# A change to a kernel

A Trainium2 kernel in Tile for eight cores. Each change is traced through the code before it is run; then its result is given, and at the end why.

## The inputs

From the reference program:

~~~python
D_MODEL = 1024
BATCH = 1
SEQ = 256
DEPTH = 2
GRID_W = 64
CTX_LEN = 256
N_MIXERS = 2
EPS = 1e-6
NA_HEADS = 16
NA_HEAD_DIM = D_MODEL // NA_HEADS
WIN_H = 8
WIN_W = 16
HG_HEADS = 8
HG_EXPAND = 128
HG_FDIM = HG_HEADS * HG_EXPAND
HG_HEAD_V = D_MODEL // HG_HEADS
CHUNK = 64
D_FF = -(-(8 * D_MODEL) // (3 * 256)) * 256
N_NA_LAYERS = (DEPTH + 1) // 2
N_HG_LAYERS = DEPTH // 2
kernel_name = 'hybrid_na_hgrn2_dit_block'
_drawn_inputs = setup_float32
def setup_float32(seed: int = 0) -> dict:
    key = jax.random.key(0)
    ks = jax.random.split(key, 20)
    f32 = jnp.float32
    def w(k, shape, fan_in):
        return jax.random.normal(k, shape, f32) * fan_in ** -0.5
    def gain(k, shape):
        return 1.0 + 0.02 * jax.random.normal(k, shape, f32)
    return {
        'x': jax.random.normal(ks[0], (BATCH, SEQ, D_MODEL), f32),
        'c': jax.random.normal(ks[1], (BATCH, D_MODEL), f32),
        'ctx': jax.random.normal(ks[2], (BATCH, CTX_LEN, D_MODEL), f32),
        'c_ctx': jax.random.normal(ks[3], (D_MODEL,), f32),
        'ada_w': w(ks[4], (DEPTH, D_MODEL, 6 * D_MODEL), D_MODEL),
        'ada_b': 0.02 * jax.random.normal(ks[5], (DEPTH, 6 * D_MODEL), f32),
        'norm1_g': gain(ks[6], (DEPTH, D_MODEL)),
        'norm2_g': gain(ks[7], (DEPTH, D_MODEL)),
        'na_w_qkv': w(ks[8], (N_NA_LAYERS, D_MODEL, 3 * D_MODEL), D_MODEL),
        'na_w_o': w(ks[9], (N_NA_LAYERS, D_MODEL, D_MODEL), D_MODEL),
        'na_q_gain': gain(ks[10], (N_NA_LAYERS, NA_HEAD_DIM)),
        'na_k_gain': gain(ks[11], (N_NA_LAYERS, NA_HEAD_DIM)),
        'na_rpb': 0.2 * jax.random.normal(ks[12], (N_NA_LAYERS, NA_HEADS, 2 * WIN_H - 1, 2 * WIN_W - 1), f32),
        'hg_w_in': w(ks[13], (N_HG_LAYERS, D_MODEL, 3 * HG_FDIM + 2 * D_MODEL), D_MODEL),
        'hg_lower': 0.5 * jax.random.normal(ks[14], (DEPTH, 2, HG_FDIM), f32),
        'hg_norm_g': gain(ks[15], (N_HG_LAYERS, HG_HEAD_V)),
        'hg_w_o': w(ks[16], (N_HG_LAYERS, D_MODEL, D_MODEL), D_MODEL),
        'ffn_w_in': w(ks[17], (DEPTH, D_MODEL, 2 * D_FF), D_MODEL),
        'ffn_w_out': w(ks[18], (DEPTH, D_FF, D_MODEL), D_FF),
    }
def setup_float32(seed=0):
    import zlib
    import numpy as np
    out = dict(_drawn_inputs(seed))
    spreads = {}
    factors = {'norm1_g': 6.269,
     'norm2_g': 2.964,
     'na_q_gain': 8.0,
     'na_k_gain': 8.0,
     'na_rpb': 7.759,
     'hg_lower': 5.12,
     'hg_norm_g': 7.36}
    for name, (base, spread) in spreads.items():
        noise = np.random.default_rng([zlib.crc32(name.encode()), seed]).standard_normal(out[name].shape)
        drawn = base * np.exp(spread * noise) if base else spread * noise
        out[name] = jnp.asarray(drawn.astype(out[name].dtype))
    for name, factor in factors.items():
        out[name] = (out[name] * factor).astype(out[name].dtype)
    return out
def setup_inputs():
    return {k: jnp.asarray(v).astype(jnp.bfloat16) for k, v in setup_float32(0).items()}
~~~

## The kernel

This version passes the check below. Parts that the changes do not touch are left out, as marked.

~~~python
import numpy as np
import ml_dtypes
from concourse import mybir
import concourse.bass as bass
BF = mybir.dt.bfloat16
F16 = mybir.dt.float16
F32 = mybir.dt.float32
I32 = mybir.dt.int32
U16 = mybir.dt.uint16
ACT = mybir.ActivationFunctionType
ALU = mybir.AluOpType
AX = mybir.AxisListType.X
G8 = [list(range(8))]
C8 = ("core_a", "core_b", "hbm")
D = 1024
T = 256
FF = 352
FFT = ((0, 128), (128, 128), (256, 96))
EPS = 1e-6
NEG = -30000.0
def input_shard_spec():
    return {
        "c": (None, C8),
        "c_ctx": (C8,),
        "ada_w": (None, C8, None),
        "norm2_g": (None, C8),
        "na_w_o": (None, None, C8),
        "na_rpb": (None, C8, None, None),
        "hg_lower": (None, None, C8),
        "hg_w_o": (None, None, C8),
        "ffn_w_out": (None, C8, None),
    }
def _consts():
# ... lines 34 to 38 left out
    lo = np.clip(qc - 8, 0, 48)[:, None]
    valid = ((kc[None] >= lo) & (kc[None] < lo + 16)).astype(float)
    neg = (1 - valid) * NEG
    small = np.concatenate([ident, heads, valid, neg, flip], 1).astype(ml_dtypes.bfloat16)
    t = np.arange(128)
    lev = [np.eye(128)]
    for l in range(7):
        same = (t[:, None] >> (l + 1)) == (t[None] >> (l + 1))
        lev.append(same & ((t[:, None] >> l) != (t[None] >> l)))
    lev = np.concatenate([m.astype(float) for m in lev], 1).astype(ml_dtypes.bfloat16)
    return small, lev
def kernel(tc, ins, outs):
    nc = tc.nc
    V, S, P, PE, SY = nc.vector, nc.scalar, nc.gpsimd, nc.tensor, nc.sync
    def full(h):
        return h[tuple(slice(None) for _ in h.shape)]
# ... lines 55 to 59 left out
    import contextlib
    with contextlib.ExitStack() as es:
        cp = es.enter_context(tc.sbuf_pool(name="persist", bufs=1))
        wk = es.enter_context(tc.sbuf_pool(name="work", bufs=2))
        pp = es.enter_context(tc.psum_pool(name="psum", bufs=1))
        tiles = {}
        def T1(shape, dt, name):
            if name not in tiles:
                tiles[name] = cp.tile(shape, dt, name=name)
            return tiles[name]
        def psum(shape, tag, bufs, dt=F32):
            return pp.tile(shape, dt, name=tag, tag=tag, bufs=bufs)
        def mm(shape=(128, 512)):
            return psum(list(shape), "mm", 4)
        def ms(shape=(128, 512)):
            return psum(list(shape), "ms", 2)
        def warm(n, cols=512):
            for _ in range(n):
                PE.matmul(wps[:, 0:cols], lhsT=wsrc[:, 0:128], rhs=wsrc[:, 0:cols], start=True, stop=True)
        def table(func):
            S.activation(dact[:], wsrc[:, 0:1], func)
        def W(shape, dt, tag, bufs=2):
            return wk.tile(shape, dt, name=tag, tag=tag, bufs=bufs)
        wsrc = T1([128, 512], BF, "wsrc")
        V.memset(wsrc[:], 0.0)
        wps = psum([128, 512], "wps", 1)
        dact = T1([128, 1], F32, "dact")
        es.enter_context(tc.manual_schedule(engines={e.engine for e in (PE, V, S, SY)}))
        pidp = P.partition_id()
        chain = []
        def wload(dst, src):
            d = SY.dma_start(out=dst, in_=src)
            if len(chain) >= 3:
                tc.add_manual_dep(d.ins, chain[-3].ins.name, mybir.DependencyInfo(mybir.DependencyClass.Sync, mybir.DependencyReason.DATA), reason="pace")
            chain.append(d)
        rowa = T1([32, 128], BF, "rowa")
        rowb = T1([32, 128], BF, "rowb")
        cst = T1([128, 512], BF, "cst")
        ada = T1([128, 6144], BF, "ada")
        ada0, ada0b = ada[:, 0:2048], ada[:, 2048:6144]
        ada1 = T1([128, 6144], BF, "ada1")
        hh_all = T1([128, 7168], BF, "hh_all")
        wf = hh_all[:, 0:6144].bitcast(F16).rearrange("p (s k j n) -> p s k j n", s=2, k=8, j=3)
        whg = hh_all[:, 0:5120].rearrange("p (k j n) -> p k j n", k=8, j=5)
        wo1 = hh_all[:, 5120:6144].rearrange("p (k n) -> p k n", k=8)
        lev = hh_all[:, 6144:7168].rearrange("p (l t) -> p l t", l=8)
        xin4 = T1([128, 4, D], BF, "xin")
        xin = [[xin4[:, 2 * s + j] for j in range(2)] for s in range(2)]
        recv = [xin4[:, 2 * s:2 * s + 2].rearrange("p a (b t) -> p (a b) t", t=T) for s in range(2)]
        S.dma_start(out=rowa[0:1, :], in_=ins["c"])
        S.dma_start(out=rowa[1:2, :], in_=ins["c_ctx"].rearrange("(o n) -> o n", o=1))
        SY.dma_start(out=cst[:], in_=small_dr[:, :])
        SY.dma_start(out=ada0, in_=ins["ada_w"][0][:, 0:2048])
# ... lines 113 to 115 left out
        wqkv = T1([128, 8, 3, 128], BF, "wqkv")
        def load_qkv(j):
            return SY.dma_start(out=wqkv[:, :, j], in_=ins["na_w_qkv"][0].rearrange("(k p) n -> p k n", p=128)[:, :, bass.ds(pid * 128 + j * D, 128)])
        load_qkv(1)
        SY.dma_start(out=rowa[2:18, :], in_=ins["ada_b"][0:1, 0:2 * D].rearrange("o (m n) -> (o m) n", n=128))
        SY.dma_start(out=rowa[18:26, :], in_=ins["norm1_g"][0:1, :].rearrange("o (m n) -> (o m) n", n=128))
        ident = cst[:, 0:128]
        heads = cst[:, 128:256]
        valid = cst[:, 256:320]
        negm = cst[:, 320:384]
        flip = cst[:, 384:512]
        ones_b = T1([128, 128], BF, "ones_b")
        V.memset(ones_b[:], 1.0)
        ident_f = T1([128, 128], F32, "ident_f")
        V.tensor_copy(out=ident_f[:], in_=ident)
        names = iter(range(100))
        def exchange(dst, src, repeat=None, rearrange=None):
            with tc.collective(replica_groups=G8, shared_outs=[dst[:]], sems=1, stream="x%d" % next(names)) as cc:
                (recv,) = cc.sems
                inc = cc.remote_dma_broadcast_einops(dst[:], src[:], remote_sem=recv, repeat=repeat, rearrange=rearrange)
                cc.wait_inc(recv, inc, acquire=[dst[:]])
# ... lines 137 to 143 left out
        V.tensor_copy(out=cs[:, 0], in_=cf[:])
        V.tensor_tensor(out=cs[:, 1], in0=cf[:], in1=cs[:, 0], op=ALU.subtract)
        def mod_products(ada, n):
            mp = mm([128, n, 2, 2])
            for j in range(n):
                PE.matmul(mp[:, j], lhsT=ada[:, 128 * j:128 * j + 128], rhs=cs[:].rearrange("p e v -> p (e v)"), start=True, stop=True)
            return mp
# ... lines 151 to 153 left out
        V.tensor_copy(out=mAs[:], in_=mp[:, :, 1])
        c = V.tensor_tensor(out=mAs[:], in0=mAs[:], in1=mp[:, :, 0], op=ALU.add)
        chain.extend([c, c, c])
        mAr = T1([128, 8, 32], F32, "mAr")
        exchange(mAr, mAs[:].rearrange("p m v -> p (m v)"), repeat="R p f -> S p R f")
# ... lines 159 to 164 left out
        def transpose_x(s, k2, dve):
            xp = (mm if s else ms)([128, 2, T])
            for e in range(2):
                k = 2 * k2 + e
                for j in range(2):
                    PE.matmul(xp[:, e, 128 * j:128 * j + 128], lhsT=xin[s][j][:, 128 * k:128 * k + 128], rhs=ident, start=True, stop=True)
            if dve:
                V.tensor_copy(out=xT[s][:, 2 * k2:2 * k2 + 2], in_=xp[:])
            else:
                S.copy(out=xT[s][:, 2 * k2:2 * k2 + 2], in_=xp[:])
        def token_sum(s, j):
            S.activation(junk[:], xin[s][j], ACT.Square, accum_out=ssx[:, s, j:j + 1])
        token_sum(1, 0)
        for k2 in range(4):
            transpose_x(1, k2, k2 % 2 == 0)
        vpa = ms()
        PE.matmul(vpa[:, 0:26], lhsT=rowa[0:26, :], rhs=cst[0:26, 0:26], start=True, stop=True)
        cola = T1([128, 26], F32, "cola")
        V.tensor_copy(out=cola[:], in_=vpa[:, 0:26])
        token_sum(1, 1)
        mA = T1([128, 16, 2], F32, "mA")
        V.tensor_reduce(out=mA[:].rearrange("p m v -> p (m v)"), in_=mAr[:].rearrange("p r f -> p f r"), axis=AX, op=ALU.add)
        V.tensor_tensor(out=mA[:], in0=mA[:], in1=cola[:, 2:18].unsqueeze(2).to_broadcast([128, 16, 2]), op=ALU.add)
        aA = T1([128, 8, 2], F32, "aA")
        V.scalar_tensor_tensor(aA[:], mA[:, 8:16], 1.0, cola[:, 18:26].unsqueeze(2).to_broadcast([128, 8, 2]), op0=ALU.add, op1=ALU.mult)
        sh = T1([128, 8, 2, 2], BF, "sh")
        V.tensor_copy(out=sh[:, :, :, 0], in_=mA[:, 0:8])
        V.tensor_tensor(out=sh[:, :, :, 1], in0=mA[:, 0:8], in1=sh[:, :, :, 0], op=ALU.subtract)
        for j in (0, 2):
            chain.append(load_qkv(j))
        SY.dma_start(out=rowb[7:19, :], in_=ins["ada_b"].rearrange("i (m n) -> (i m) n", n=D)[:, bass.ds(pid * 128, 128)])
        SY.dma_start(out=rowb[19:20, :], in_=ins["norm1_g"][1:2, bass.ds(pid * 128, 128)])
        SY.dma_start(out=rowb[0:2, :], in_=ins["norm2_g"])
        SY.dma_start(out=rowb[2:6, :], in_=ins["hg_lower"].rearrange("a b n -> (a b) n"))
        SY.dma_start(out=rowb[6:7, :], in_=ins["hg_norm_g"])
        for i, nm in ((20, "na_q_gain"), (21, "na_k_gain")):
            src = bass.AP(tensor=ins[nm].tensor, offset=ins[nm].offset, ap=[[64, 1], [0, 2], [1, 64]])
            SY.dma_start(out=rowb[i:i + 1, :].rearrange("o (a b) -> o a b", a=2), in_=src)
        braw = T1([128, 2, 6, 64], BF, "braw")
        rpb = ins["na_rpb"]
        for h in range(2):
            for hf in range(2):
                src = bass.AP(tensor=rpb.tensor, offset=rpb.offset + h * 465 + (5 - hf) * 31 + 15 - 63,
                              ap=[[1, 64], [31, 6], [1, 64]])
                SY.dma_start(out=braw[64 * hf:64 * hf + 64, h], in_=src)
        for j in range(2):
            wload(ada0b[:, 2048 * j:2048 * j + 2048], ins["ada_w"][0][:, 2048 + 2048 * j:4096 + 2048 * j])
        for j in range(3):
            wload(ada1[:, 2048 * j:2048 * j + 2048], ins["ada_w"][1][:, 2048 * j:2048 * j + 2048])
        wo = T1([128, 8, 128], BF, "wo")
        wload(wo[:], ins["na_w_o"][0].rearrange("(k p) n -> p k n", p=128))
        def load_ffn(i, win, wout):
            for kh in range(2):
                for j in range(2):
                    wload(win[:, 4 * kh:4 * kh + 4, j],
                          ins["ffn_w_in"][i].rearrange("(k p) n -> p k n", p=128)[:, 4 * kh:4 * kh + 4, bass.ds(pid * FF + j * 8 * FF, FF)])
            wload(wout[:, 0:2], ins["ffn_w_out"][i][0:256, :].rearrange("(t p) n -> p t n", p=128))
            wload(wout[0:96, 2], ins["ffn_w_out"][i][256:352, :])
        win0 = T1([128, 8, 2, FF], BF, "win")
        wout0 = T1([128, 3, D], BF, "wout")
        load_ffn(0, win0, wout0)
        win1 = ada[:, 0:8 * 2 * FF].rearrange("p (k j n) -> p k j n", k=8, j=2)
        wout1 = wqkv[:].rearrange("p k j n -> p (k j n)").rearrange("p (t n) -> p t n", t=3)
        X = [T1([128, T], F32, "X0"), T1([128, T], F32, "X1")]
        def fold(E, s, j):
            for k in range(8):
                if E is S:
                    S.mul(out=wf[:, s, k, j], in_=wqkv[:, k, j], mul=aA[:, k, s:s + 1])
                else:
                    E.tensor_scalar(wf[:, s, k, j], wqkv[:, k, j], aA[:, k, s:s + 1], None, op0=ALU.mult)
                yield
        def finish(gen):
            while True:
                try:
                    next(gen)
                except StopIteration as e:
                    return e.value
        def weave(a, b):
            live = [a, b, b]
            while live:
                for g in list(live):
                    if g in live:
                        try:
                            next(g)
                        except StopIteration:
                            live = [x for x in live if x is not g]
        def rsqrt_small(x, n, tag):
            return finish(rsqrt_steps(x, n, tag))
        def rsqrt_steps(x, n, tag):
            yi = W([128, n], I32, tag + "i")
            V.tensor_single_scalar(yi[:], x.bitcast(I32), 1, op=ALU.logical_shift_right)
            yield
            V.tensor_scalar(yi[:], yi[:], -1.0, float(0x5F3759DF), op0=ALU.mult, op1=ALU.add)
            yield
            y = yi[:].bitcast(F32)
            for it in range(2):
                t = W([128, n], F32, tag + "t", 3)
                V.scalar_tensor_tensor(t[:], y, -0.5, y, op0=ALU.mult, op1=ALU.mult)
                yield
                V.tensor_tensor(out=t[:], in0=t[:], in1=x, op=ALU.mult)
                yield
                y2 = W([128, n], F32, tag + "y", 4)
                V.scalar_tensor_tensor(y2[:], t[:], 1.5, y, op0=ALU.add, op1=ALU.mult)
                yield
                y = y2[:]
            return y
        def hilo(r, n, tag):
            rh = W([128, 2, n], BF, tag)
            V.tensor_copy(out=rh[:, 0], in_=r)
            V.tensor_tensor(out=rh[:, 1], in0=r, in1=rh[:, 0], op=ALU.subtract)
            return rh
        def rstd_cols(ss, n, m=2, src=None):
            return finish(rstd_steps(ss, n, m, src))
        def rstd_steps(ss, n, m=2, src=None):
            if n:
                V.tensor_scalar(ss, ss if src is None else src, 1.0 / n, EPS, op0=ALU.mult, op1=ALU.add)
                yield
            r = yield from rsqrt_steps(ss, m, "nw%d" % m)
            return r, hilo(r, m, "rh%d" % m)
        def spread(rh, o=0, sbuf=True):
            rb = ms()
            for j in range(2):
                for e in range(2):
                    PE.matmul(rb[:, 128 * j:128 * j + 128], lhsT=rh[:, e, o + j:o + j + 1].to_broadcast([128, 128]), rhs=ident, start=(e == 0), stop=(e == 1))
            if not sbuf:
                return rb
            rbc = W([128, T], F32, "rbc", 3)
            S.copy(out=rbc[:], in_=rb[:, 0:T])
            return rbc
        PW = 262
        def gather_send(s, a, sh, name):
            return gather_out(gather_prep(s, a, sh), name)
        def gather_prep(s, a, sh):
            payu = W([128, PW], U16, "pay")
            pay = payu[:].bitcast(BF)
            sq = W([128, T], BF, "sq")
            S.activation(sq[:], X[s][:], ACT.Square)
            V.tensor_scalar(pay[:, 0:T], X[s][:], a[:, s:s + 1], None, op0=ALU.mult)
            V.tensor_copy(out=pay[:, T:T + 1], in_=sh)
            V.memset(pay[:, T + 1:T + 2], 0.0)
            return payu, pay, sq
        def gather_out(prep, name):
            payu, pay, sq = prep
            sp = ms()
            for j in range(2):
                PE.matmul(sp[:, j:j + 1], lhsT=sq[:, 128 * j:128 * j + 128], rhs=ones_b[:, 0:1], start=True, stop=True)
            V.tensor_scalar(pay[:, T + 2:T + 6].bitcast(F32), sp[:, 0:2], 1.0 / D, EPS / 8, op0=ALU.mult, op1=ALU.add)
            evu = T1([128, 8, PW], U16, name)
            exchange(evu, payu, repeat="R p f -> S p R f")
            return evu[:].bitcast(BF)
        def gather_stats(ev):
            return finish(gather_steps(ev))
        def gather_steps(ev):
            ss = W([128, 2], F32, "ss")
            V.tensor_reduce(out=ss[:], in_=ev[:, :, T + 2:T + 6].bitcast(F32).rearrange("p r j -> p j r"), axis=AX, op=ALU.add)
            yield
            return (yield from rstd_steps(ss[:], None))
        def proj(ev, w, m=128):
            ps = mm()
            for k in range(8):
                PE.matmul(ps[:m, 0:T + 1], lhsT=w(k), rhs=ev[:, k, 0:T + 1], start=(k == 0), stop=(k == 7))
            return ps
        def proj_v(ev, w, ps=None):
            ps = mm([128, 3, 128]) if ps is None else ps
            for k in range(8):
                PE.matmul(ps[:, 2], lhsT=ev[:, k, T:T + 1].to_broadcast([128, 128]), rhs=w(k), start=(k == 0), stop=(k == 7))
            for j in range(2):
                for k in range(8):
                    PE.matmul(ps[:, j], lhsT=ev[:, k, 128 * j:128 * j + 128], rhs=w(k), start=(k == 0), stop=(k == 7))
            return ps
        def take_v(ps, rstd, dst):
            bv = W([128, 128], F32, "bv")
            S.copy(out=bv[:], in_=ps[:, 2])
            for j in range(2):
                V.scalar_tensor_tensor(dst[:, j], ps[:, j], rstd[:, j:j + 1], bv[:], op0=ALU.mult, op1=ALU.add)
        def scaled(ps, rbc, m=128, tag="tsc", bufs=3):
            t = W([128, T], F32, tag, bufs)
            V.tensor_tensor(out=t[:m], in0=ps[:m, 0:T], in1=rbc[:m], op=ALU.mult)
            b = W([128, 1], F32, tag + "b", bufs)
            V.tensor_copy(out=b[:m], in_=ps[:m, T:T + 1])
            return t, b
        def mod_send(mp, m, name):
            snd = T1([128, 8, m, 2], F32, name + "_s")
            V.tensor_copy(out=snd[:], in_=mp[:, :, 1].rearrange("p (m s) v -> p s m v", s=8))
            V.tensor_tensor(out=snd[:], in0=snd[:], in1=mp[:, :, 0].rearrange("p (m s) v -> p s m v", s=8), op=ALU.add)
            rcv = T1([128, 8, m * 2], F32, name + "_r")
            exchange(rcv, snd[:].rearrange("p s m v -> p s (m v)"), rearrange="R p S f -> S p R f")
            return rcv
        def mod_take(rcv, m, name, bias):
            md = T1([128, m, 2], F32, name)
            V.tensor_reduce(out=md[:].rearrange("p m v -> p (m v)"), in_=rcv[:].rearrange("p r f -> p f r"), axis=AX, op=ALU.add)
            V.tensor_tensor(out=md[:], in0=md[:], in1=bias.unsqueeze(2).to_broadcast([128, m, 2]), op=ALU.add)
            return md
        def amul(sc, g, name):
            a = T1([128, 2], F32, name)
            V.tensor_scalar(a[:], sc, 1.0, g, op0=ALU.add, op1=ALU.mult)
            return a
        bias = T1([128, 2, 6, 64], BF, "bias")
        colb = T1([128, 22], F32, "colb")
        nrm2 = [colb[:, 0:1], colb[:, 1:2]]
        hgn = colb[:, 6:7]
        gq = T1([128, 1], F32, "gq")
        qT = [T1([128, T], F16, "qT%d" % s) for s in range(2)]
        kT = T1([128, 2, T], F16, "kT")
        vv = T1([128, 4, 128], BF, "vv")
        heads2 = cst[:, 128:256:64]
        got = []
        def token_rstd():
            got.append((yield from rstd_steps(ssx[:].rearrange("p s j -> p (s j)"), D, 4)))
        def qk_mm(s, which):
            ps = mm()
            for k in range(8):
                PE.matmul(ps[:, 0:T], lhsT=wf[:, s, k, which], rhs=xT[s][:, k], start=(k == 0), stop=(k == 7))
            return ps
        def qk_bias(which, ps):
            for k in range(8):
                PE.matmul(ps[:, T:T + 4], lhsT=wqkv[:, k, which], rhs=sh[:, k].rearrange("p s e -> p (s e)"), start=(k == 0), stop=(k == 7))
            b = W([128, 2], F32, "bqk", 2)
            V.tensor_reduce(out=b[:], in_=ps[:, T:T + 4].rearrange("p (s e) -> p s e", e=2), axis=AX, op=ALU.add)
            return b
        def v_mm(s, ps):
            for k in range(8):
                PE.matmul(ps[:, 2], lhsT=sh[:, k, s, 0:1].to_broadcast([128, 128]), rhs=wqkv[:, k, 2], start=(k == 0), stop=(k == 7))
            for j in range(2):
                for k in range(8):
                    PE.matmul(ps[:, j], lhsT=xT[s][:, k, 128 * j:128 * j + 128], rhs=wf[:, s, k, 2], start=(k == 0), stop=(k == 7))
            return ps
        def qk_sq(s, which, ps, rbc):
            t = W([128, T], F32, "tqk%d" % which, 2)
            V.tensor_tensor(out=t[:], in0=ps[:, 0:T], in1=rbc[:], op=ALU.mult)
            b = bqk[which][:, s:s + 1]
            sq = W([128, T], BF, "qsq", 4)
            S.activation(sq[:], t[:], ACT.Square, bias=b)
            return t, b, sq
        def qk_stats(sqs):
            st = ms([128, 2, 2, 2, 2])
            for s in range(2):
                for which in range(2):
                    for j in range(2):
                        PE.matmul(st[:, s, which, j], lhsT=sqs[s][which][2][:, 128 * j:128 * j + 128], rhs=heads2, start=True, stop=True)
            ss = W([128, 16], F32, "ss16", 1)
            V.tensor_scalar(ss[:], st[:].rearrange("p s w j h -> p (s w j h)"), 1.0 / 64, EPS, op0=ALU.mult, op1=ALU.add)
            return hilo(rsqrt_small(ss[:], 16, "n16"), 16, "rh16")
        def qk_wide(s, rh):
            rw = W([128, 2, 8, 64], BF, "rw8")
            V.tensor_copy(out=rw[:, 0], in_=rh[:, 0, 8 * s:8 * s + 8].unsqueeze(2).to_broadcast([128, 8, 64]))
            S.copy(out=rw[:, 1], in_=rh[:, 1, 8 * s:8 * s + 8].unsqueeze(2).to_broadcast([128, 8, 64]))
            return rw
        def qk_spread(rw):
            rb = ms([128, 2, T])
            for which in (1, 0):
                for j in range(2):
                    c = 4 * which + 2 * j
                    for e in range(2):
                        PE.matmul(rb[:, which, 128 * j:128 * j + 128], lhsT=rw[:, e, c:c + 2].rearrange("p h f -> p (h f)"), rhs=ident, start=(e == 0), stop=(e == 1))
            return rb
        def qk_norm(sqs, rbs, s, which):
            t, b, _ = sqs[s][which]
            if which:
                V.scalar_tensor_tensor(kT[:, s], t[:], b, rbs[s][:, 1], op0=ALU.add, op1=ALU.mult)
            else:
                V.tensor_tensor(out=qT[s][:], in0=t[:], in1=rbs[s][:, 0], op=ALU.mult)
        def q_gain(s):
            t, b, _ = sqs[s][0]
            V.tensor_scalar(t[:], t[:], b, gq[:], op0=ALU.add, op1=ALU.mult)
        def folds(*items):
            for it in items:
                yield from fold(*it)
        finish(fold(V, 1, 1))
        k1 = qk_mm(1, 1)
        bk = qk_bias(1, k1)
        finish(fold(V, 0, 1))
        token_sum(0, 0)
        for k2 in range(4):
            transpose_x(0, k2, k2 == 1)
            if k2 == 1:
                token_sum(0, 1)
        for s in (1, 0):
            P.tensor_copy(out=X[s][:], in_=xT[s][:, bass.ds(pidp, 1), :].rearrange("p o t -> p (o t)"))
        k0 = qk_mm(0, 1)
        weave(token_rstd(), folds((V, 1, 0), (V, 0, 0)))
        rx, rhx = got[0]
        rstds = [rx[:, 0:2], rx[:, 2:4]]
        q1 = qk_mm(1, 0)
        bq = qk_bias(0, q1)
        bqk = (bq, bk)
        rbc1 = spread(rhx, 2)
        rbc0 = spread(rhx, 0)
        q0 = qk_mm(0, 0)
        vpb = ms()
        PE.matmul(vpb[:, 0:22], lhsT=rowb[0:22, :], rhs=cst[0:22, 0:22], start=True, stop=True)
        V.tensor_copy(out=colb[:], in_=vpb[:, 0:22])
        V.tensor_scalar(gq[:], colb[:, 20:21], colb[:, 21:22], 0.125, op0=ALU.mult, op1=ALU.mult)
        finish(fold(S, 1, 2))
        finish(fold(P, 0, 2))
        P.tensor_tensor(out=bias[:], in0=braw[:], in1=valid.unsqueeze(1).unsqueeze(1).to_broadcast([128, 2, 6, 64]), op=ALU.mult)
        P.tensor_tensor(out=bias[:], in0=bias[:], in1=negm.unsqueeze(1).unsqueeze(1).to_broadcast([128, 2, 6, 64]), op=ALU.add)
        sk1 = qk_sq(1, 1, k1, rbc1)
        sk0 = qk_sq(0, 1, k0, rbc0)
        sq1 = qk_sq(1, 0, q1, rbc1)
        sq0 = qk_sq(0, 0, q0, rbc0)
        v1 = v_mm(1, psum([128, 2, T], "oT", 1)[:].rearrange("p s t -> p (s t)")[:, 0:384].rearrange("p (j t) -> p j t", j=3))
        sqs = ((sq0, sk0), (sq1, sk1))
        v0 = v_mm(0, mm([128, 3, 128]))
        rh = qk_stats(sqs)
        warm(8)
        q_gain(0)
        q_gain(1)
        take_v(v1, rstds[1], vv[:, 2:4])
        take_v(v0, rstds[0], vv[:, 0:2])
        rw1, rw0 = qk_wide(1, rh), qk_wide(0, rh)
        rb1, rb0 = qk_spread(rw1), qk_spread(rw0)
        rbs = (rb0, rb1)
        warm(3)
        qk_norm(sqs, rbs, 1, 1)
        qk_norm(sqs, rbs, 0, 1)
        qk_norm(sqs, rbs, 0, 0)
        oT = psum([128, 2, T], "oT", 1)
        def att_scores(u):
            s, h, i = u
            hs = slice(64 * h, 64 * h + 64)
            k0, nk = (0, 512) if s == 0 else (256, 256)
            sc = mm()
            keys = kT[hs].rearrange("p s t -> p (s t)")[:, k0:k0 + nk]
            PE.matmul(sc[:, 0:nk], lhsT=qT[s][hs, 128 * i:128 * i + 128], rhs=keys, start=True, stop=(s == 1))
            if s == 0:
                PE.matmul(sc[:, 0:T], lhsT=flip, rhs=bias[:, h, 2 - 2 * i:6 - 2 * i].rearrange("p d c -> p (d c)"), start=False, stop=True)
            return sc
        def att_exp(u, sc):
            nk = 512 if u[0] == 0 else 256
            mx = W([128, 1], F32, "mx", 4)
            V.tensor_reduce(out=mx[:], in_=sc[:, 0:nk], axis=AX, op=ALU.max, negate=True)
            pr = W([128, 512], BF, "pr", 3)
            sm = W([128, 1], F32, "sm", 4)
            S.activation(pr[:, 0:nk], sc[:, 0:nk], ACT.Exp, bias=mx[:], accum_out=sm[:])
            return pr, sm
        def att_transpose(u, st):
            pr, sm = st
            nt = 4 if u[0] == 0 else 2
            V.reciprocal(out=sm[:], in_=sm[:])
            dg = W([128, 128], BF, "dgb", 3)
            V.tensor_scalar(dg[:], ident, sm[:], None, op0=ALU.mult)
            pt = ms()
            for n in range(nt):
                PE.matmul(pt[:, 128 * n:128 * n + 128], lhsT=pr[:, 128 * n:128 * n + 128], rhs=dg[:], start=True, stop=True)
            pts = W([128, 512], BF, "pts", 3)
            S.copy(out=pts[:, 0:128 * nt], in_=pt[:, 0:128 * nt])
            return pts
        def att_out(u, pts):
            s, h, i = u
            hs = slice(64 * h, 64 * h + 64)
            kts = (0, 1, 2, 3) if s == 0 else (2, 3)
            for n, kt in enumerate(kts):
                PE.matmul(oT[hs, s, 128 * i:128 * i + 128], lhsT=vv[:, kt, hs], rhs=pts[:, 128 * n:128 * n + 128],
                          start=(n == 0), stop=(n == len(kts) - 1))
        def o_send(s, name):
            ob = W([128, T], BF, "ob")
            V.tensor_copy(out=ob[:], in_=oT[:, s])
            ev = T1([128, 8, T], BF, name)
            exchange(ev, ob, repeat="R p f -> S p R f")
            return ev
        def residual(s, ev, w, g):
            ps = mm()
            for k in range(8):
                PE.matmul(ps[:, 0:T], lhsT=w(k), rhs=ev[:, k], start=(k == 0), stop=(k == 7))
            V.scalar_tensor_tensor(X[s][:], ps[:, 0:T], g, X[s][:], op0=ALU.mult, op1=ALU.add)
        units = [(s, h, i) for s in range(2) for h in range(2) for i in range(2)]
        sts, pts, evo = {}, {}, {}
# ... lines 533 to 561 left out
        class Ffn:
            def __init__(self, s, ev, win, wout):
                self.s, self.ev, self.win, self.wout = s, ev, win, wout
                self.act = W([128, 3, T], BF, "act")
            def stats(self):
                ss = W([128, 2], F32, "ss")
                c = V.tensor_reduce(out=ss[:], in_=self.ev[:, :, T + 2:T + 6].bitcast(F32).rearrange("p r j -> p j r"), axis=AX, op=ALU.add)
                self.rh = rstd_cols(ss[:], None)[1]
                return c
            def half(self, t, j):
                o, m = FFT[t]
                return proj(self.ev, lambda k: self.win[:, k, j, o:o + m], m)
            def pre_a(self, t, ps):
                m = FFT[t][1]
                ta, ba = scaled(ps, self.rbc, m)
                sa = W([128, T], F32, "sa")
                S.activation(sa[:m], ta[:m], ACT.Silu, bias=ba[:m])
                return sa
            def pre_u(self, t, ps):
                return scaled(ps, self.rbc, FFT[t][1], "tsu", 2)
            def post(self, t, sa, u):
                m = FFT[t][1]
                V.scalar_tensor_tensor(self.act[:m, t], u[0][:m], u[1][:m], sa[:m], op0=ALU.add, op1=ALU.mult)
            def up01(self, pa=None):
                p0 = [pa or self.half(0, 0), self.half(0, 1)]
                p1 = [self.half(1, 0)]
                self.rbc = spread(self.rh)
                p1.append(self.half(1, 1))
                s0 = self.pre_a(0, p0[0]), self.pre_u(0, p0[1])
                s1 = self.pre_a(1, p1[0])
                self.post(0, *s0)
                return s1, self.pre_u(1, p1[1])
            def up2(self, s1, between=None, halves=False):
# ... lines 595 to 608 left out
                for j in range(2):
                    js = slice(128 * j, 128 * j + 128)
                    V.tensor_tensor(out=tu[:m, js], in0=pu[:m, js], in1=self.rbc[:m, js], op=ALU.mult)
                    V.scalar_tensor_tensor(self.act[:m, 2, js], tu[:m, js], bu[:m], sa[:m, js], op0=ALU.add, op1=ALU.mult)
            def down(self):
                snd = W([128, 8, T], BF, "snd")
                pss = [mm([128, 2, T]) for _ in range(4)]
                def part(q, e, t):
                    m = FFT[t][1]
                    o = 128 * (2 * q + e)
                    PE.matmul(pss[q][:, e], lhsT=self.wout[:m, t, o:o + 128], rhs=self.act[:m, t], start=(t == 0), stop=(t == 2))
# ... lines 620 to 622 left out
                for q in range(4):
                    part(q, 0, 2)
                    for t in range(3):
                        part(q, 1, t)
                    (V.tensor_copy if q % 2 else S.copy)(out=snd[:, 2 * q:2 * q + 2], in_=pss[q][:])
                exchange(recv[self.s], snd, rearrange="R p S f -> S p R f")
            def down_half(self, j):
                js = slice(128 * j, 128 * j + 128)
                snd = W([128, 8, 128], BF, "sndh")
                for b in range(2):
                    ps = mm([128, 4, 128])
                    for i in range(4):
                        o = 128 * (4 * b + i)
                        for t, (_, m) in enumerate(FFT):
                            PE.matmul(ps[:, i], lhsT=self.wout[:m, t, o:o + 128], rhs=self.act[:m, t, js], start=(t == 0), stop=(t == 2))
                    (V.tensor_copy if b else S.copy)(out=snd[:, 4 * b:4 * b + 4], in_=ps[:])
                rcv = xin4[:, j].rearrange("p (r t) -> p r t", r=8)
                exchange(rcv, snd, rearrange="R p S f -> S p R f")
                return rcv
            def take(self, g):
                residual(self.s, recv[self.s], lambda k: ident, g)
# ... lines 644 to 646 left out
        c = f0.stats()
        chain.extend([c, c, c])
        for j in (3, 4, 0, 1, 2):
            wload(whg[:, :, j], ins["hg_w_in"][0].rearrange("(k p) n -> p k n", p=128)[:, :, bass.ds(pid * 128 + j * D, 128)])
# ... lines 651 to 665 left out
        evs = []
        f1.up2(None, lambda: evs.append(gather_out(prep, "g3l")))
        evl = evs[0]
        nlb = T1([128, 2], F32, "nlb")
        dl = T1([128, 2], F32, "dl")
        V.tensor_tensor(out=dl[:], in0=colb[:, 2:4], in1=colb[:, 4:6], op=ALU.subtract)
        S.activation(dl[:], dl[:], ACT.Tanh, scale=0.5)
        V.tensor_scalar(nlb[:], dl[:], 1.0, 0.25, op0=ALU.add, op1=ALU.mult)
        nnlb = T1([128, 2], F32, "nnlb")
        nnl = V.tensor_scalar(nnlb[:], nlb[:], -1.0, None, op0=ALU.mult)
        def gates_take(pss, rbc, kk, ff):
            finish(gates_steps(pss, rbc, kk, ff))
        def gates_steps(pss, rbc, kk, ff, E=V):
            ts = []
            for d in range(2):
# ... lines 681 to 683 left out
                V.tensor_scalar(b[:], pss[d][:, T:T + 1], 0.5, None, op0=ALU.mult)
                S.activation(t[:], t[:], ACT.Tanh, bias=b[:], scale=0.5)
                ts.append(t)
                yield
            for d in range(2):
                t = ts[d]
                E.tensor_scalar(kk[:, d], t[:], nnlb[:, d:d + 1], nlb[:, d:d + 1], op0=ALU.mult, op1=ALU.add)
                yield
                E.tensor_scalar(ff[:, d], kk[:, d], -1.0, 1.0, op0=ALU.mult, op1=ALU.add)
                yield
        kl = T1([128, 2, T], F32, "kl")
# ... lines 695 to 698 left out
        rstl, rhl = gather_stats(evl)
        chain.extend([nnl] * 3)
        load_ffn(1, win1, wout1)
        f1.down()
# ... lines 703 to 709 left out
        t, b = scaled(pq, rbl)
        S.activation(qs[:], t[:], ACT.Silu, bias=b[:])
        pv = proj_v(evl, lambda k: whg[:, k, 1])
        pg = proj(evl, lambda k: whg[:, k, 2])
        tots = [fl]
        def total(l):
            nb = T >> (l + 1)
            tv = tots[l][:].rearrange("p c (n e) -> p c n e", e=2)
            t2 = T1([128, 2, nb], F32, "tot%d" % (l + 1))
            V.tensor_tensor(out=t2[:], in0=tv[:, :, :, 0], in1=tv[:, :, :, 1], op=ALU.mult)
            tots.append(t2)
        X4 = xT[1][:].rearrange("p k t -> p (k t)").bitcast(F32).rearrange("p (c t) -> p c t", c=4)
        S.copy(out=X4[:, 1], in_=kl[:, 1])
        V.tensor_tensor(out=X4[:, 0], in0=qs[:], in1=fl[:, 0], op=ALU.mult)
        V.tensor_tensor(out=X4[:, 3], in0=qs[:], in1=fl[:, 1], op=ALU.mult)
        S.copy(out=X4[:, 2], in_=kl[:, 0])
        qk0 = T1([128, 2, T], BF, "qk0")
        S.copy(out=qk0[:, 0], in_=qs[:])
        V.tensor_tensor(out=qk0[:, 1], in0=kl[:, 0], in1=kl[:, 1], op=ALU.add)
        am = [T1([128, 8, 128], BF, "am%d" % j) for j in range(2)]
        ab = T1([128, 2, 128], BF, "ab")
        qe = T1([128, 2, T], BF, "qe")
        qks = [qk0]
        def level_scores(hb):
            for j in range(2):
                js = slice(128 * j, 128 * j + 128)
                ap_ = mm([128, 4, 128])
                for l in range(4):
                    q_ = qks[4 * hb + l]
                    PE.matmul(ap_[:, l], lhsT=q_[:, 1, js], rhs=q_[:, 0, js], start=True, stop=True)
                V.tensor_tensor(out=am[j][:, 4 * hb:4 * hb + 4], in0=ap_[:], in1=lev[:, 4 * hb:4 * hb + 4], op=ALU.mult)
        def level(l):
# ... lines 742 to 746 left out
            tv = tots[l][:].rearrange("p c (n e) -> p c n e", e=2)
            S.copy(out=Qv[:, :, :, 1], in_=Xv[:, 0:2, :, 1])
            S.copy(out=Qv[:, ::-1, :, 0], in_=Xv[:, 2:4, :, 0])
            qks.append(qk)
            if l < 7:
                bc = [tv[:, :, :, e].unsqueeze(3).to_broadcast([128, 2, nb, h]) for e in range(2)]
                V.tensor_tensor(out=Xv[:, 0:2, :, 1], in0=Xv[:, 0:2, :, 1], in1=bc[0], op=ALU.mult)
                yield
                V.tensor_tensor(out=Xv[:, 2:4, :, 0], in0=Xv[:, 2:4, :, 0], in1=bc[1], op=ALU.mult)
                total(l)
                yield
            else:
                S.copy(out=qe[:, 0, 0:128], in_=X4[:, 0, 0:128])
                S.copy(out=qe[:, 1, 128:256], in_=X4[:, 3, 128:256])
                V.tensor_scalar(qe[:, 0, 128:256], X4[:, 0, 128:256], tots[7][:, 0, 0:1], None, op0=ALU.mult)
                V.tensor_scalar(qe[:, 1, 0:128], X4[:, 3, 0:128], tots[7][:, 1, 1:2], None, op0=ALU.mult)
# ... lines 763 to 768 left out
        def levels(ls):
            for l in ls:
                yield from level(l)
        def context():
# ... lines 773 to 777 left out
            yield from gates_steps(pss, rbcc, kc, fc, P)
            take_v(pvc, rstc, vc)
            yield
            kds = []
            for d in range(2):
                pr = W([128, T], F32, "prd")
                V.memset(pr[:, T - 1:T] if d == 0 else pr[:, 0:1], 1.0)
                if d == 0:
                    V.tensor_tensor_scan(out=pr[:, T - 2::-1], data0=fc[:, 0, T - 1:0:-1], data1=zer[:, 0:T - 1], initial=1.0, op0=ALU.mult, op1=ALU.add)
                else:
                    V.tensor_tensor_scan(out=pr[:, 1:T], data0=fc[:, 1, 0:T - 1], data1=zer[:, 0:T - 1], initial=1.0, op0=ALU.mult, op1=ALU.add)
                yield
                kd = W([128, T], BF, "kd")
                P.tensor_tensor(out=kd[:], in0=kc[:, d], in1=pr[:], op=ALU.mult)
                kds.append(kd)
                yield
            Sst = [T1([128, 128], BF, "S0"), T1([128, 128], BF, "S1")]
            for d in range(2):
# ... lines 796 to 798 left out
                kt = W([128, T], BF, "kds")
                S.copy(out=kt[:], in_=kp[:, 0:T])
                yield
                sp = ms()
                for j in range(2):
                    PE.matmul(sp[:, 0:128], lhsT=kt[:, 128 * j:128 * j + 128], rhs=vc[:, j], start=(j == 0), stop=(j == 1))
                S.copy(out=Sst[d][:], in_=sp[:, 0:128])
                yield
            return Sst
        def late_values():
            t, b = scaled(pg, rbl)
            S.activation(gs[:], t[:], ACT.Silu, bias=b[:])
            yield
            take_v(pv, rstl, vl)
            yield
        out_ = []
        def extras():
            steps = context()
            for _ in range(16):
                next(steps)
                yield
            yield from late_values()
            out_.append((yield from steps))
        def all_levels():
            yield from levels(range(8))
            level_scores(0)
            yield
            level_scores(1)
            yield
# ... lines 828 to 830 left out
        for j in range(2):
            js = slice(128 * j, 128 * j + 128)
            jo = slice(128 * (1 - j), 128 * (1 - j) + 128)
            PE.matmul(ap_[:, j], lhsT=qks[8][:, 1, js], rhs=qks[8][:, 0, jo], start=True, stop=True)
        S.copy(out=ab[:], in_=ap_[:, 0:2])
        ops = psum([128, 2, T], "oT", 1)[:, 0]
        PE.matmul(ops, lhsT=wsrc[:, 0:128], rhs=wsrc[:, 0:T], start=True, stop=False)
# ... lines 838 to 851 left out
        def scale_gate():
            yield
            yield
            V.scalar_tensor_tensor(gs[:], ops, hgn, gs[:], op0=ALU.mult, op1=ALU.mult)
            yield
        def readout_rstd():
            out_.append((yield from rstd_steps(ss[:], 128, 2, hp[:, 0:2])))
        weave(readout_rstd(), scale_gate())
        rb = spread(out_[-1][1], 0, False)
        oh = W([128, T], BF, "ob")
        V.tensor_tensor(out=oh[:], in0=gs[:], in1=rb[:, 0:T], op=ALU.mult)
# ... lines 863 to 872 left out
        xt = W([128, T], F32, "rbc", 3)
        S.copy(out=xt[:], in_=xtp[:, 0:T])
        fl_ = Ffn(0, evf, win1, wout1)
        warm(8)
# ... lines 877 to 881 left out
        for j in range(2):
            fp = ms()
            for k in range(8):
                PE.matmul(fp[:, 0:128], lhsT=rcvs[j][:, k], rhs=dg2[:], start=(k == 0), stop=(k == 7))
            V.tensor_tensor(out=fo[:, j], in0=fp[:, 0:128], in1=xt[:, 128 * j:128 * j + 128], op=ALU.add)
            exchange(fin[:, j], fo[:, j], repeat="R p f -> S p R f")
        for j in range(2):
            SY.dma_start(out=out[0, 128 * j:128 * j + 128, :], in_=fin[:, j].rearrange("p r f -> p (r f)"))
~~~

## The check

Each version is built for the chip and then run in the instruction-level simulator with its race detector on. The run must end, and the outputs must be finite and agree with the reference within bounds. A version can fail by a data race, a semaphore race, a deadlock, NaN or inf, wrong values, a read of memory that it has not written, or a refusal by the build. The simulator fills memory that was never written with NaN and refuses most reads of bytes that still belong to an earlier tile. Tile gives a tile its slot at its first write; tiles of one tag take their slots in the order in which the code first writes them, while other ready work may be reordered; a deadlock over slots is found when the kernel is built. The race detector takes semaphore waits and drains, with what follows from them, as order. Queue order serves between TensorE's matmuls and transposes, except in the row-tile case below; on another engine it does not order a compute instruction's write after an earlier compute instruction's read, whatever the distance. It also counts as data races, when nothing orders them, two engines on one PSUM bank and 32-partition quadrant, reads included; two matmuls from different row tiles of one tiling mode into one bank and quadrant; and two Pool instructions in which different Q7 cores both read or both write the same 16 partitions, the cores being counted from each operand's start partition. A wait on an engine's compute instruction covers its earlier compute instructions. Most reads of SBUF or PSUM bytes last written under another tensor's name are refused, padding included.

## Change 1, to the kernel above

~~~diff
--- before.py
+++ after.py
@@ -190,8 +190,7 @@
         sh = T1([128, 8, 2, 2], BF, "sh")
         V.tensor_copy(out=sh[:, :, :, 0], in_=mA[:, 0:8])
         V.tensor_tensor(out=sh[:, :, :, 1], in0=mA[:, 0:8], in1=sh[:, :, :, 0], op=ALU.subtract)
-        for j in (0, 2):
-            chain.append(load_qkv(j))
+        chain.append(load_qkv(0))
         SY.dma_start(out=rowb[7:19, :], in_=ins["ada_b"].rearrange("i (m n) -> (i m) n", n=D)[:, bass.ds(pid * 128, 128)])
         SY.dma_start(out=rowb[19:20, :], in_=ins["norm1_g"][1:2, bass.ds(pid * 128, 128)])
         SY.dma_start(out=rowb[0:2, :], in_=ins["norm2_g"])
@@ -207,6 +206,7 @@
                 src = bass.AP(tensor=rpb.tensor, offset=rpb.offset + h * 465 + (5 - hf) * 31 + 15 - 63,
                               ap=[[1, 64], [31, 6], [1, 64]])
                 SY.dma_start(out=braw[64 * hf:64 * hf + 64, h], in_=src)
+        chain.append(load_qkv(2))
         for j in range(2):
             wload(ada0b[:, 2048 * j:2048 * j + 2048], ins["ada_w"][0][:, 2048 + 2048 * j:4096 + 2048 * j])
         for j in range(3):
@@ -251,23 +251,10 @@
         def rsqrt_small(x, n, tag):
             return finish(rsqrt_steps(x, n, tag))
         def rsqrt_steps(x, n, tag):
-            yi = W([128, n], I32, tag + "i")
-            V.tensor_single_scalar(yi[:], x.bitcast(I32), 1, op=ALU.logical_shift_right)
-            yield
-            V.tensor_scalar(yi[:], yi[:], -1.0, float(0x5F3759DF), op0=ALU.mult, op1=ALU.add)
-            yield
-            y = yi[:].bitcast(F32)
-            for it in range(2):
-                t = W([128, n], F32, tag + "t", 3)
-                V.scalar_tensor_tensor(t[:], y, -0.5, y, op0=ALU.mult, op1=ALU.mult)
-                yield
-                V.tensor_tensor(out=t[:], in0=t[:], in1=x, op=ALU.mult)
-                yield
-                y2 = W([128, n], F32, tag + "y", 4)
-                V.scalar_tensor_tensor(y2[:], t[:], 1.5, y, op0=ALU.add, op1=ALU.mult)
-                yield
-                y = y2[:]
-            return y
+            y = W([128, n], F32, tag + "y", 4)
+            P.tensor_scalar(y[:], x, -0.5, None, op0=ALU.pow)
+            yield
+            return y[:]
         def hilo(r, n, tag):
             rh = W([128, 2, n], BF, tag)
             V.tensor_copy(out=rh[:, 0], in_=r)
@@ -360,6 +347,8 @@
             V.tensor_scalar(a[:], sc, 1.0, g, op0=ALU.add, op1=ALU.mult)
             return a
         bias = T1([128, 2, 6, 64], BF, "bias")
+        P.tensor_tensor(out=bias[:], in0=braw[:], in1=valid.unsqueeze(1).unsqueeze(1).to_broadcast([128, 2, 6, 64]), op=ALU.mult)
+        P.tensor_tensor(out=bias[:], in0=bias[:], in1=negm.unsqueeze(1).unsqueeze(1).to_broadcast([128, 2, 6, 64]), op=ALU.add)
         colb = T1([128, 22], F32, "colb")
         nrm2 = [colb[:, 0:1], colb[:, 1:2]]
         hgn = colb[:, 6:7]
@@ -379,6 +368,7 @@
         def qk_bias(which, ps):
             for k in range(8):
                 PE.matmul(ps[:, T:T + 4], lhsT=wqkv[:, k, which], rhs=sh[:, k].rearrange("p s e -> p (s e)"), start=(k == 0), stop=(k == 7))
+        def bias_take(ps):
             b = W([128, 2], F32, "bqk", 2)
             V.tensor_reduce(out=b[:], in_=ps[:, T:T + 4].rearrange("p (s e) -> p s e", e=2), axis=AX, op=ALU.add)
             return b
@@ -408,7 +398,7 @@
         def qk_wide(s, rh):
             rw = W([128, 2, 8, 64], BF, "rw8")
             V.tensor_copy(out=rw[:, 0], in_=rh[:, 0, 8 * s:8 * s + 8].unsqueeze(2).to_broadcast([128, 8, 64]))
-            S.copy(out=rw[:, 1], in_=rh[:, 1, 8 * s:8 * s + 8].unsqueeze(2).to_broadcast([128, 8, 64]))
+            (S.copy if s else V.tensor_copy)(out=rw[:, 1], in_=rh[:, 1, 8 * s:8 * s + 8].unsqueeze(2).to_broadcast([128, 8, 64]))
             return rw
         def qk_spread(rw):
             rb = ms([128, 2, T])
@@ -432,7 +422,7 @@
                 yield from fold(*it)
         finish(fold(V, 1, 1))
         k1 = qk_mm(1, 1)
-        bk = qk_bias(1, k1)
+        qk_bias(1, k1)
         finish(fold(V, 0, 1))
         token_sum(0, 0)
         for k2 in range(4):
@@ -441,37 +431,33 @@
                 token_sum(0, 1)
         for s in (1, 0):
             P.tensor_copy(out=X[s][:], in_=xT[s][:, bass.ds(pidp, 1), :].rearrange("p o t -> p (o t)"))
+        finish(fold(S, 1, 2))
         k0 = qk_mm(0, 1)
         weave(token_rstd(), folds((V, 1, 0), (V, 0, 0)))
         rx, rhx = got[0]
         rstds = [rx[:, 0:2], rx[:, 2:4]]
         q1 = qk_mm(1, 0)
-        bq = qk_bias(0, q1)
-        bqk = (bq, bk)
+        qk_bias(0, q1)
+        q0 = qk_mm(0, 0)
         rbc1 = spread(rhx, 2)
         rbc0 = spread(rhx, 0)
-        q0 = qk_mm(0, 0)
+        bqk = [bias_take(q1), bias_take(k1)]
         vpb = ms()
         PE.matmul(vpb[:, 0:22], lhsT=rowb[0:22, :], rhs=cst[0:22, 0:22], start=True, stop=True)
         V.tensor_copy(out=colb[:], in_=vpb[:, 0:22])
         V.tensor_scalar(gq[:], colb[:, 20:21], colb[:, 21:22], 0.125, op0=ALU.mult, op1=ALU.mult)
-        finish(fold(S, 1, 2))
-        finish(fold(P, 0, 2))
-        P.tensor_tensor(out=bias[:], in0=braw[:], in1=valid.unsqueeze(1).unsqueeze(1).to_broadcast([128, 2, 6, 64]), op=ALU.mult)
-        P.tensor_tensor(out=bias[:], in0=bias[:], in1=negm.unsqueeze(1).unsqueeze(1).to_broadcast([128, 2, 6, 64]), op=ALU.add)
         sk1 = qk_sq(1, 1, k1, rbc1)
         sk0 = qk_sq(0, 1, k0, rbc0)
         sq1 = qk_sq(1, 0, q1, rbc1)
         sq0 = qk_sq(0, 0, q0, rbc0)
+        finish(fold(V, 0, 2))
         v1 = v_mm(1, psum([128, 2, T], "oT", 1)[:].rearrange("p s t -> p (s t)")[:, 0:384].rearrange("p (j t) -> p j t", j=3))
         sqs = ((sq0, sk0), (sq1, sk1))
+        q_gain(0)
+        q_gain(1)
         v0 = v_mm(0, mm([128, 3, 128]))
         rh = qk_stats(sqs)
         warm(8)
-        q_gain(0)
-        q_gain(1)
-        take_v(v1, rstds[1], vv[:, 2:4])
-        take_v(v0, rstds[0], vv[:, 0:2])
         rw1, rw0 = qk_wide(1, rh), qk_wide(0, rh)
         rb1, rb0 = qk_spread(rw1), qk_spread(rw0)
         rbs = (rb0, rb1)
@@ -479,6 +465,8 @@
         qk_norm(sqs, rbs, 1, 1)
         qk_norm(sqs, rbs, 0, 1)
         qk_norm(sqs, rbs, 0, 0)
+        take_v(v1, rstds[1], vv[:, 2:4])
+        take_v(v0, rstds[0], vv[:, 0:2])
         oT = psum([128, 2, T], "oT", 1)
         def att_scores(u):
             s, h, i = u
~~~

### Trace

1. Hunks, in order.
 - `load_qkv(2)` moves on the SY queue from before the `rowb` loads to after the `braw` loads. It writes `wqkv[:, :, 2]` and stays a `chain` entry.
 - `rsqrt_steps` becomes one `P.tensor_scalar(y[:], x, -0.5, None, op0=ALU.pow)` with one yield. Tags ending in "i" and "t" vanish; "y" keeps 4 slots.
 - The two Pool operations that make `bias` move up beside its definition.
 - `qk_bias` is split; `bias_take` holds the reduction on PSUM columns T to T+4.
 - `qk_wide` uses Vector for `rw[:, 1]` when s is 0.
 - `fold(S, 1, 2)` moves up; `fold(P, 0, 2)` becomes `fold(V, 0, 2)`; `q0` precedes the two `spread` calls; `bqk` becomes a list.
 - `q_gain` moves before `v0`; both `take_v` calls move after `qk_norm`.

2. Pace chain. Does the move change which instruction `chain[-3]` names? Before the first printed `wload` the list ends load 0, load 2, in both versions. The first printed `wload` waits on the entry before load 0, the second on load 0, the third on load 2. Load 2 is issued before all three, so no wait points forward. Its readers, `fold(S, 1, 2)`, `fold(V, 0, 2)` and `v_mm`, stand later in the code and take a data dependency on those bytes.

3. Operands of the pow. GpSimd cannot touch PSUM, as the Trainium skill's PSUM page says, so is any `x` in PSUM? `qk_stats` passes `ss[:]`, a work tile that Vector wrote from `st`. `gather_steps` and `Ffn.stats` pass `ss` work tiles. `token_rstd` passes `ssx`, written through `accum_out` and then scaled in place. `readout_rstd` passes `ss[:]` with `hp[:, 0:2]` as `src`, and `V.tensor_scalar(ss, ss if src is None else src, ...)` does that PSUM read on Vector; the definition of that `ss` is left out. In the printed calls the pow operand is therefore a result in SBUF. Output and input are F32, and every tile starts at partition 0.

4. Value of the pow. The old code formed an estimate from bits and two Newton steps: t = -0.5·y·y·x, then (t + 1.5)·y, which approximates x to the power -0.5. The new form is that power itself. Could x be zero or negative? `rstd_steps` adds EPS, `gather_out` adds EPS / 8 on each of eight senders, and `qk_stats` adds EPS, all to sums of squares. No NaN arises there. The Trainium skill does not say whether GpSimd supports a power operation; that stays as a remaining build risk.

5. Slots of "y". Each call used to take two of four slots; now it takes one. A result such as `rstl` is read late by `take_v(pv, rstl, vl)`. The nw2 calls between are few, chiefly the one for the context, so four slots are roomier than before. `rx` is the "nw4" tile and is read by the moved `take_v` calls through `rstds`; that tag has just one printed caller.

6. Yield counts. Fewer yields can break `for _ in range(16): next(steps)`, because an exhausted generator would raise inside `extras`. The printed part of `context` yields: `gates_steps` 2 + 4 = 6, one after `take_v`, 2 × 2 = 4 in the scan loop, 2 × 2 = 4 in the state loop, total 15. Part of `context` is left out. The old body cleared sixteen nexts, so it had at least one more yield. If that is `gather_steps`, the old contribution was 1 + 8 = 9 (total 24), and the new one is 1 + 1 = 2 (total 17). If `rstd_steps(..., None)` alone supplies it, the new total is 16, and sixteen nexts still succeed. Then `yield from steps` returns `Sst`. No StopIteration is met in either form.

7. What the shift does. With 17, the sixteenth next now reaches the first yield of d = 1 in the state loop, where before it stopped after `take_v(pvc, ...)`. So `late_values` runs later and `pg` and `pv` keep their "mm" slots longer. Does another "mm" request come in between that needs them? The state loop asks for `sp = ms()`; the line making `kp` is left out, but even one "mm" tile would be a third. The gate products were read earlier. `level_scores` takes "mm" only after eight levels, and seven of those print two yields each, at least 14 rounds, while `extras` advances twice a round and reaches `late_values` by about round 9. The slots are free by then.

8. `weave` with short generators. `token_rstd` does its scale, its pow, then `hilo`; `got` is appended before removal, and `got[0]` is read after the weave. `readout_rstd` against `scale_gate`: round one issues the scale and passes two empty yields; round two issues the pow and the `gs` product; round three finishes. `out_[-1]` is the right entry.

9. Moved bias. `braw` is filled by four DMAs and `cst` by one, all earlier in the code. Pool does not appear in the set given to `manual_schedule`. Could Pool block on `braw` while SY waits on Pool? The SY loads before `braw` have no Pool producer, so no ring forms. Both operations span 128 partitions from 0, so each core keeps its own 16. The second reads what the first wrote, and Tile adds the wait. Its first reader, the `flip` matmul in `att_scores`, comes later.

10. `bias_take`. The call order is `bias_take(q1), bias_take(k1)`, giving index 0 for q and 1 for k, as `bqk[which]` expects. Are the banks intact? "mm" has four slots: `k1`, `k0`, `q1`, `q0`. The s = 0 transposes use `ms`, so nothing takes over `k1` before it is read; `v0` comes after `qk_sq(1, 1, k1, rbc1)`. In each bank `qk_bias` starts only after `qk_mm` ended, on disjoint columns, so its start flag damages no open sum. "bqk" has two slots and two tiles.

11. Folds. `fold(V, 0, 2)` writes `wf[:, 0, k, 2]` before `v_mm(0)` reads it; `fold(S, 1, 2)` writes `wf[:, 1, k, 2]` before `v_mm(1)`. Scalar reads `aA[:, k, 1:2]` as its factor, written long before. Scalar waits on load 2 there, and the SY queue in front of that load does not need Scalar's later work.

12. `q_gain` overwrites `t` while `S.activation(sq[:], t[:], ACT.Square, bias=b)` must read the old value. That activation is earlier in the code, and Tile places a wait for a write after a read on another engine. `gq` is already written, and `qk_norm` reads the gained `t` afterwards.

13. Late `take_v`. `v1` sits in the single "oT" slot. The new `oT` tile is first written by `att_out`, after `take_v(v1, ...)` has read. Is there a ring? `qk_norm` needs `rb1` and `rb0`, from PE matmuls on `ms` slots: `st` is released by the `ss` read, and `rb1` and `rb0` fill two. None needs "oT" or `v0`'s "mm" slot. `vv` is written before `att_out` reads it.

14. `qk_wide` with s = 0 puts two Vector writes into disjoint halves of `rw`; its readers follow.

15. Weighing. No printed line yields a race, a stale read or a slot cycle. The riskiest new access is the Pool pow, whose operand is made safe by `ss = W([128, 16], F32, "ss16", 1)` and its kin in SBUF; the yield count closes at sixteen or more. The residual risk is a builder refusal of that operation, or a left-out caller. The forecast is that the version passes.

Verdict before the run: it passes the check (chance of passing: 84 in 100).

### Result

The version was refused by the build.

~~~text
AssertionError: tensor_scalar on nc.gpsimd: op0=pow and op1=bypass must each be one of bypass, add, subtract, mult, max, min, is_equal, is_gt, is_ge, is_le, is_lt, the Pool engine's TENSOR_SCALAR op set (neuron-cc: NCC_IXCG966 "Instruction engine check failed (Pool)"; a bit-vector op pair is a Vector-engine-only form there, NCC_IBIR766). not_equal and the bit-vector ops run on nc.vector.tensor_scalar; divide, pow, mod and abs_max on neither engine's tensor_scalar
~~~

## Trying a fix

The build names `tensor_scalar on nc.gpsimd` with `op0=pow` and `op1=bypass`. The listed Pool set holds bypass but not pow. The only printed pow is `P.tensor_scalar(y[:], x, -0.5, None, op0=ALU.pow)`, which the change put into `rsqrt_steps`; steps 4 and 15 left it as a risk. Every reciprocal square root passes through it, the first by way of `token_rstd`. The message adds that pow is on neither engine's tensor_scalar, so changing `P` to `V` cures nothing. The repair has to supply x to the power -0.5 from accepted operations. Pool also lacks the shift that begins the estimate, so the shift and two Newton steps return on Vector. One place serves all callers. The other printed Pool arithmetic uses mult and add through `tensor_tensor`.

~~~diff
--- before.py
+++ after.py
@@ -252,8 +252,21 @@
             return finish(rsqrt_steps(x, n, tag))
         def rsqrt_steps(x, n, tag):
-            y = W([128, n], F32, tag + "y", 4)
-            P.tensor_scalar(y[:], x, -0.5, None, op0=ALU.pow)
-            yield
-            return y[:]
+            yi = W([128, n], I32, tag + "i")
+            V.tensor_single_scalar(yi[:], x.bitcast(I32), 1, op=ALU.logical_shift_right)
+            yield
+            V.tensor_scalar(yi[:], yi[:], -1.0, float(0x5F3759DF), op0=ALU.mult, op1=ALU.add)
+            yield
+            y = yi[:].bitcast(F32)
+            for it in range(2):
+                t = W([128, n], F32, tag + "t", 3)
+                V.scalar_tensor_tensor(t[:], y, -0.5, y, op0=ALU.mult, op1=ALU.mult)
+                yield
+                V.tensor_tensor(out=t[:], in0=t[:], in1=x, op=ALU.mult)
+                yield
+                y2 = W([128, n], F32, tag + "y", 4)
+                V.scalar_tensor_tensor(y2[:], t[:], 1.5, y, op0=ALU.add, op1=ALU.mult)
+                yield
+                y = y2[:]
+            return y
         def hilo(r, n, tag):
             rh = W([128, 2, n], BF, tag)
~~~

No pow remains, and every restored operation is one that the passing kernel ran on Vector. The body yields eight times again, so the sixteen nexts in `extras` find the earlier count. Tags ending in "i" and "t" take back their small slots, which fitted before. `rx` stays alive until the late `take_v` calls have read it, and, since "nw4" has one printed caller, no other printed call waits for its slot. The moved folds, bias operations and loads carry the remaining risk. Chance of passing: 90 in 100.

The patched version passed the check.

The run confirms that the build accepts the restored body and that the rest of the change passes; the patched version was not run on a chip. The patch cures the fault and gives up the one-instruction power on Pool. The moved lines passed only together. The cause's "The other printed Pool arithmetic uses mult and add through `tensor_tensor`" is false: `gates_steps(pss, rbcc, kc, fc, P)` runs `E.tensor_scalar` on Pool.

## Why change 1 failed

The build tests `op0` and `op1` of a `tensor_scalar` on Pool against that engine's set for the form, and pow is not in the set. The rule comes from the build's message, which names the operations and neither the operand's place nor its dtype. Before the change, the shift, the multiplications and the additions of `rsqrt_steps` all ran on Vector in forms that the build accepts.

On a chip. The build refuses this version, so no program exists and nothing reaches a chip.

The trace in hindsight. Step 3 is true as far as it goes: it looked only at where the pow's operands lie and at their dtype. Step 4 then left the operation itself as "a remaining build risk", and step 15 wrongly forecast a pass over that open question. Whether the operation belongs to the engine's set for that instruction form was never closed.

The printed code gave a sign: the other printed Pool arithmetic uses `mult` or `add`, as in `finish(fold(P, 0, 2))`, and no other printed line uses pow. The removed body, a bit shift and two Newton steps on Vector, was also a reason to doubt the one-instruction form.

Step 7 rests on lines that are not printed, the one that makes `kp` and the call that weaves `extras` with the levels, so its slot and round counts are inferred. Step 6 weighed only two guesses for the generator that supplies the missing yields. Neither bears on the refusal, and the patched version has the old yields again, so its pass does not test the counts for the short body. The trace named no second fault.

To carry over. When a change brings in an ALU operation that no other line uses on that engine and in that instruction form, check the operation against the engine's set for that form, not just its operands. On Pool, `tensor_scalar` takes mult and add but refuses pow.
